# A change to a kernel

A Trainium2 kernel in raw Bass. Each change is traced through the code before it is run; then its result is given, and at the end why.

## The inputs

From the reference program:

~~~python
D_MODEL = 2048
BATCH = 1
SEQ = 256
DEPTH = 1
CTX_LEN = 256
GRID_W = 64
EPS = 1e-6
N_MOD = 6
CONV_DIM = 2048
CONV_WIDTH = 31
DN_HEADS = 16
DN_DK = 128
DN_DV = 128
DN_QK = DN_HEADS * DN_DK
DN_V = DN_HEADS * DN_DV
SHORT_CONV = 5
CHUNK = 64
PEER_HEADS = 8
PEER_KEYS = 128
PEER_EXPERTS = PEER_KEYS * PEER_KEYS
PEER_QDIM = 256
PEER_HALF = PEER_QDIM // 2
PEER_TOPK = 16
PEER_BLOCK = 128
COL_GLU = 2 * CONV_DIM
COL_QKV = 2 * DN_QK + DN_V
COL_Z = DN_V
COL_AB = 4 * DN_HEADS
COL_BR = 2 * D_MODEL
IN_COLS = COL_GLU + COL_QKV + COL_Z + COL_AB + COL_BR
BRANCH_WIDTH = 1024
N_BRANCH = 3
A_HEADS = 8
A_KEY = 128
A_VAL = BRANCH_WIDTH // A_HEADS
A_FDIM = A_HEADS * A_KEY
A_CHUNK = 64
B_HEADS = 8
B_HDIM = BRANCH_WIDTH // B_HEADS
B_CONV = 4
B_C = 8.0
C_HDIM = 64
C_HEADS = BRANCH_WIDTH // C_HDIM
C_GROUPS = 2
C_STATE = 128
C_CONV = 4
C_CHUNK = 128
C_CONV_DIM = BRANCH_WIDTH + 2 * C_GROUPS * C_STATE
IN_COLS_2 = sum(SPLITS)
_first_inputs = second_inputs
def setup_inputs(seed=0):
    out = dict(first_inputs(seed))
    for name, value in second_inputs(seed + 1).items():
        if name != "x":
            out[name + "_2"] = value
    return out
def setup_inputs(seed=0):
    import zlib
    import numpy as np
    out = dict(_drawn_inputs(seed))
    spreads = {}
    factors = {'conv_b': 3.73,
     'conv_ln_g': 2.973,
     'conv_ln_b': 5.666,
     'dn_norm_g': 3.004,
     'ssd_d_2': 28.961}
    for name, (base, spread) in spreads.items():
        noise = np.random.default_rng([zlib.crc32(name.encode()), seed]).standard_normal(out[name].shape)
        drawn = base * np.exp(spread * noise) if base else spread * noise
        out[name] = jnp.asarray(drawn.astype(out[name].dtype))
    for name, factor in factors.items():
        out[name] = (out[name] * factor).astype(out[name].dtype)
    return out
~~~

## The kernel

This version passes the check below. Parts that the changes do not touch are left out, as marked.

~~~python
import concourse.bass as bass
from concourse import mybir
from contextlib import ExitStack
P = 128
D = 2048
KT = D // P
L = 256
EPS = 1e-6
SLOTS = 4
HEADS = 16
SHORT = 5
WIDTH = 31
# ... lines 13 to 31 left out
def flat(ap):
    return ap.rearrange("p s c -> p (s c)")
class Core:
# ... lines 35 to 37 left out
        sem = lambda name: ctx.enter_context(nc.semaphore(name))
        at = -(-nc.sbuf_base // 32) * 32
# ... lines 40 to 47 left out
        self.mod_x, self.mod_c = sb("mod_x", [P, 96]), sb("mod_c", [P, 32])
        self.gain1, self.gain2 = sb("gain1", [P, 32]), sb("gain2", [P, 16])
        self.eps, self.neg_a = sb("eps", [P, 2]), sb("neg_a", [P, 1])
        self.gst = sb("gst", [P, 4, 2])[:]
        self.norm_cols = sb("norm_cols", [P, 48])
        self.ps = [ctx.enter_context(nc.psum_tensor(f"bank{b}", [P, 512], F32)) for b in range(8)]
# ... lines 54 to 59 left out
        self.tile_done, self.tile_out = sem("tile_done"), sem("tile_out")
        self.tokens_in, self.taps_in, self.eps_set = sem("tokens_in"), sem("taps_in"), sem("eps_set")
        self.raw_loaded = [sem(f"weights_in_raw{r}") for r in range(2)]
        self.hi_done, self.lo_done, self.half_done = sem("weights_hi"), sem("weights_lo"), sem("half_multiplied")
# ... lines 64 to 73 left out
    def sem(self, stage, name):
        if stage not in self.stage_sems:
            taken = self.stage_sems[stage] = []
            def finish():
                self.nc.clear_and_free_semaphores(taken)
                self.nc.all_engine_barrier()
            stage.callback(finish)
        self.stage_sems[stage].append(self.nc.alloc_semaphore(name))
        return self.stage_sems[stage][-1]
    def t(self, slot, n):
        return self.arena[:, slot:slot + n, :]
    def r(self, slot, n):
        return self.rounded[slot // 4][:, slot % 4:slot % 4 + n, :]
# ... lines 87 to 156 left out
        def evacuate(eng):
            with eng.Fori(0, groups) as g:
                for r in range(SLOTS):
                    eng.wait_ge(k.tile_done, g * SLOTS + (s0 + r + 1))
                    evac(eng, g * SLOTS + r, k.ps[r][:, 0:n]).then_inc(k.tile_out, 1)
# ... lines 162 to 230 left out
        sem = k.raw_loaded[r] if following is None else k.slot_loaded[r]
# ... lines 232 to 297 left out
def first_stage(k, w, following, side_sync):
# ... lines 299 to 305 left out
    RING = 6
# ... lines 307 to 309 left out
    piece = lambda n: flat(k.t(96 + 8 * (n % RING), 8))
# ... lines 311 to 316 left out
    both = k.silu_c[:].rearrange("p (b t) -> p t b", b=2)
# ... lines 318 to 320 left out
    with ExitStack() as stage:
        sem = lambda n: k.sem(stage, f"first_{n}")
# ... lines 323 to 326 left out
        squared, added, summed, root, inverse, normed = (sem(n) for n in (
# ... lines 328 to 411 left out
        def _(act):
# ... lines 413 to 421 left out
            def context(t):
                act.activation(tile(48, t), tokens(t)[:, L:2 * L], ACT.Identity, bias=k.mod_c[:, t:t + 1],
                               scale=k.gain1[:, KT + t:KT + t + 1]).then_inc(c_done, 1)
            def evacuate(j):
                act.wait_ge(k.half_done, 2 * (s + j + 1))
                act.wait_ge(c_done, j // 2 + 1)
                act.activation(tile(GATE, j), k.ps[j % 4][:, 0:L], ACT.Sigmoid).then_inc(k.tile_out, 1)
# ... lines 429 to 446 left out
            for t in range(KT):
                act.wait_ge(normed, t + 1)
                act.activation(k.r(HI + t, 1)[:, 0, :], tokens(t)[:, 0:L], ACT.Identity, bias=k.mod_x[:, t:t + 1],
                               scale=k.gain1[:, t:t + 1]).then_inc(h_high, 1)
# ... lines 451 to 534 left out
def grid_conv_side(k):
# ... lines 536 to 539 left out
    piece = lambda p: flat(k.t(160 + 8 * (p % 2), 8))
    sums = [flat(k.t(176 + 2 * a, 2)) for a in range(2)]
# ... lines 542 to 608 left out
        at = COL_AT["b_mod"][0] + 32
# ... lines 610 to 621 left out
def channel_norm(k, name, tile, tiles, per_sum, n, scale, bias, tmp0, before=None, after=None, beside=None):
    nc = k.nc
    tmp = lambda r: k.t(tmp0 + 2 * r, 2).rearrange("p s c -> p (s c)")[:, 0:n]
    sums = 4 // per_sum
    bank = (lambda r: k.ps[r]) if per_sum == 1 else (lambda r: k.ps[0])
    nafter = 2 if after is not None else 1
    with ExitStack() as stage:
        sem = lambda s: k.sem(stage, f"{name}_{s}")
        activated, squared, summed, root, inverse, scaled = (sem(s) for s in (
# ... lines 631 to 661 left out
        def _(act):
            with act.Fori(0, tiles // 4) as g:
# ... lines 664 to 666 left out
                for r in range(sums):
                    act.wait_ge(summed, g * sums + (r + 1))
                    act.activation(tmp(r), bank(r * per_sum)[:, 0:n], ACT.Sqrt, bias=bias,
                                   scale=scale).then_inc(root, 1)
# ... lines 671 to 699 left out
def query_stage(k, w, hi, lo, w_next):
# ... lines 701 to 708 left out
    with ExitStack() as stage:
        sem = lambda n: k.sem(stage, f"query_{n}")
        summed, meaned, centred, squared, added, step, silued = (sem(n) for n in (
# ... lines 712 to 752 left out
            def evacuate(j):
                act.wait_ge(k.half_done, 2 * (s + j + 1))
                act.copy(k.t(160 + j, 1)[:, 0, :], k.ps[j % 4][:, 0:L]).then_inc(k.tile_out, 1)
# ... lines 756 to 803 left out
def conv_stage(k, w, following3, scratch):
# ... lines 805 to 820 left out
    with ExitStack() as stage:
        sem = lambda n: k.sem(stage, f"conv_{n}")
# ... lines 823 to 826 left out
        sq_done, summed, pick_set, split_high, split_low = (sem(n) for n in (
            "squared", "summed", "pick_set", "split_high", "split_low"))
        root, inverse, norm_out = ([sem(f"{n}_{m}") for m in ("keys", "queries")] for n in ("root", "inverse", "norm_out"))
# ... lines 830 to 902 left out
        def _(pe):
            def sums(first, last):
                for n in range(first, last):
                    if n == 0:
                        pe.wait_ge(pick_set, 2)
                    pe.wait_ge(sq_done, n + 1)
                    h, out = (n, k.ps[7][0:HEADS, :]) if n < HEADS else (n - HEADS, k.ps[4][0:HEADS, 0:L])
                    pe.matmul(out, one_row(h), flat(square(n)), start=(h == 0), stop=(h == HEADS - 1)).then_inc(summed, 1)
# ... lines 911 to 957 left out
        def _(act):
            def evacuate(j):
                act.wait_ge(tile_ready, j + 1)
                act.copy(k.t(64 + j, 1)[:, 0, :], k.ps[j % 4][:, 0:L]).then_inc(tile_kept, 1)
# ... lines 962 to 976 left out
            for t in range(KT):
                act.wait_ge(ln_scaled, t + 1)
                act.activation(x(t), x(t), ACT.Silu, bias=k.col("ln_b")[:, t:t + 1],
                               scale=k.col("ln_g")[:, t:t + 1]).then_inc(ln_done, 1)
# ... lines 981 to 1119 left out
        at = slice(32 * b, 32 * b + 32)
# ... lines 1121 to 1135 left out
def delta_prepare(k, w, hi, lo, slot_of, following3, scratch):
# ... lines 1137 to 1162 left out
    with ExitStack() as stage:
        sem = lambda n: k.sem(stage, f"prep_{n}")
# ... lines 1165 to 1262 left out
        def _(act):
# ... lines 1264 to 1268 left out
            def evacuate(j):
                act.wait_ge(k.half_done, 2 * (s + j + 1))
                if j == 0:
                    act.wait_ge(k.spilled, 80)
                if j == 24:
                    act.wait_ge(k.last_spilled, 16)
                if j == 32:
                    for b in range(2):
                        act.wait_ge(m_out[b], 16 * HEADS // 2)
                        act.wait_ge(aq_out[b], 16 * HEADS // 2)
                act.activation(k.t(slot_of(j), 1)[:, 0, :], k.ps[j % 4][:, 0:L],
                               ACT.Sigmoid if j >= 32 else ACT.Copy).then_inc(k.tile_out, 1)
            def gates(q):
                act.wait_ge(k.tile_out, e0 + 4 * q + 4)
# ... lines 1283 to 1295 left out
            def differences(h, d):
# ... lines 1297 to 1299 left out
                for c in range(CHUNKS):
                    ins = act.activation(e[h % 2][:, d, c, :], grow[h % 2][:, d, c, :], ACT.Relu,
                                         bias=percol(k.gsum, h, c, d), scale=-1.0)
                if d == 1:
                    ins.then_inc(relu_done, 1)
            def decays(h, d):
                act.wait_ge(relu_done, h + 1)
                for c in range(CHUNKS):
                    ins = act.activation(e[h % 2][:, d, c, :], e[h % 2][:, d, c, :], ACT.Exp,
                                         bias=lnbeta(h, c, d), scale=-1.0)
# ... lines 1310 to 1362 left out
        def _(dve):
            def low(j, q):
                dve.wait_ge(k.hi_done, 2 * (s + j) + q + 1)
                dve.tensor_tensor(k.staged(1, q), k.raw(j % 2)[:, q * 1024:(q + 1) * 1024], k.staged(0, q),
                                  ALU.subtract).then_inc(k.lo_done, 1)
            def differences(h):
# ... lines 1369 to 1371 left out
                for d in range(2):
                    ins = dve.tensor_tensor(e[h % 2][:, d], gsum4[:, :, d, h:h + 1].broadcast_to([P, CHUNKS, P]),
                                            grow[h % 2][:, d], ALU.subtract)
                ins.then_inc(diff_done, 1)
            def matrices(h):
# ... lines 1377 to 1380 left out
                kk = k.ps[4 + h % 2][:].unsqueeze(1).broadcast_to([P, 2, 512])
                dve.scalar_tensor_tensor(out=wide(m_[h % 2]), in0=kk, scalar=-1.0, in1=wide(e[h % 2]), op0=ALU.mult,
                                         op1=ALU.mult).then_inc(n_done, 1)
            def attention(h):
                dve.wait_ge(eg_done, h + 1)
                q = query(h).rearrange("p c t -> p (c t)").unsqueeze(1).broadcast_to([P, 2, L])
                qk = k.ps[6 + h % 2][:, 0:L].unsqueeze(1).broadcast_to([P, 2, L])
# ... lines 1388 to 1395 left out
            def substitute():
                for n in range(4):
                    v = blk[n % 2].rearrange("p (i j) -> p i j", j=32)
                    dve.wait_ge(zeroed, n + 1)
                    for i in range(30):
# ... lines 1401 to 1406 left out
                        dve.tensor_tensor(p, v[:, r, t:t + 1].broadcast_to([P, nr, ncol]),
                                          v[:, t:t + 1, c].broadcast_to([P, nr, ncol]), ALU.mult).then_inc(sub_step, 1)
# ... lines 1409 to 1445 left out
def delta_scan(k, y_slot, gate_slot, z_slot, hi_slot, lo_slot, scratch):
    nc = k.nc
    four = lambda ap: ap.rearrange("p (c t) -> p c t", t=P)
    both = lambda ap: ap.rearrange("p (d c t) -> p d c t", d=2, t=P)
    flat4 = lambda ap: ap.rearrange("p c t -> p (c t)")
    at = lambda slot, n: flat(k.t(slot, n))
# ... lines 1452 to 1456 left out
    USES = 10
# ... lines 1458 to 1467 left out
    bank = lambda b: four(k.ps[b][:])
    S, O = (0, 1), (2, 3)
    o = lambda h: k.t(lo_slot + h, 1)[:, 0, :]
    square, root = k.t(194, 1)[:, 0, :], k.t(195, 1)[:, 0, :]
    W0, W1, X5, T0, T1, Y5, Z5, X6, N, Z6 = range(10)
    sums = lambda h: k.ps[4 + (USES * (h + 1) + (N if h + 1 < HEADS else W0)) % 4][:, 0:L]
# ... lines 1474 to 1479 left out
    col = lambda ap, h, d: ap.rearrange("p (c d h) -> p c d h", c=CHUNKS, d=2)[:, :, d, h:h + 1].broadcast_to([P, CHUNKS, P])
# ... lines 1481 to 1483 left out
    with ExitStack() as stage:
        sem = lambda n: k.sem(stage, f"dn_{n}")
# ... lines 1486 to 1490 left out
        tr_ready, ksc_done, kneg_done, vtok_done, w_ready, o_ready, o_kept, gated = (sem(n) for n in (
            "turned", "k_scaled", "k_negated", "v_kept", "w_ready", "o_ready", "o_kept", "gated"))
        squared, summed, rooted, inverted, o_gated, normed, o_high, o_low = (sem(n) for n in (
# ... lines 1494 to 1568 left out
        def _(pe):
# ... lines 1570 to 1676 left out
            def norm_sums(h):
                pe.wait_ge(squared, h + 1)
# ... lines 1679 to 1682 left out
                pe.matmul(sums(h), k.ones[:], square, start=True, stop=True).then_inc(summed, 1)
# ... lines 1684 to 1716 left out
        def _(act):
            def vnew(h, s):
                for d in range(2):
                    act.wait_ge(new_ready[d], 4 * h + s + 1)
                    act.copy(vn[d], bank(S[d])[:, 1, :]).then_inc(vn_done[d], 1)
            def values(n):
# ... lines 1723 to 1726 left out
                act.copy(vtok[n % 2], ahead(n, T1)).then_inc(vtok_done, 1)
            def x5_out(n):
# ... lines 1729 to 1731 left out
                act.copy(x5, ahead(n, X5)).then_inc(x5_kept, 1)
            def x6_out(n):
# ... lines 1734 to 1736 left out
                act.copy(x6, ahead(n, X6)).then_inc(x6_kept, 1)
            def z5_out(n):
# ... lines 1739 to 1743 left out
                for b in (0, 2):
                    act.copy(invt[n % 2][quarter(b), 0, :, quarter(b + 1)], z[quarter(b), :, quarter(b + 1)])
                act.copy(r6[quarter(2), :, quarter(3)], z[quarter(2), :, quarter(3)]).then_inc(z5_kept[0], 1)
            def z6_out(n):
                act.wait_ge(z6_ready, n + 1)
                act.copy(invt[n % 2][LOW, 0, :, HIGH], ahead(n, Z6)[LOW, :, HIGH]).then_inc(z6_kept[0], 1)
            def squares(h):
                act.wait_ge(o_kept, 2 * (h + 1))
                if h > 0:
                    act.wait_ge(summed, h)
                act.activation(square, o(h), ACT.Square).then_inc(squared, 1)
            def roots(h):
                act.wait_ge(summed, h + 1)
                if h > 0:
                    act.wait_ge(normed, h)
                act.activation(root, sums(h), ACT.Sqrt, bias=k.eps[:, 0:1], scale=1.0 / P).then_inc(rooted, 1)
            def high(h):
                act.wait_ge(normed, h + 1)
                act.activation(k.r(hi_slot + h, 1)[:, 0, :], o(h), ACT.Copy).then_inc(o_high, 1)
# ... lines 1763 to 1793 left out
        def _(dve):
            def scaled(n, dst, table, done):
# ... lines 1796 to 1843 left out
            def inverse(h):
                dve.wait_ge(rooted, h + 1)
                dve.reciprocal(root, root).then_inc(inverted, 1)
            def gate(h):
                dve.wait_ge(squared, h + 1)
                dve.scalar_tensor_tensor(out=o(h), in0=o(h), scalar=k.col("dn_g"), in1=k.t(z_slot + h, 1)[:, 0, :],
                                         op0=ALU.mult, op1=ALU.mult).then_inc(o_gated, 1)
            def normalize(h):
                dve.wait_ge(inverted, h + 1)
                dve.wait_ge(o_gated, h + 1)
                dve.tensor_tensor(o(h), o(h), root, ALU.mult).then_inc(normed, 1)
            def low(h):
                dve.wait_ge(o_high, h + 1)
                dve.tensor_tensor(k.r(lo_slot + h, 1)[:, 0, :], o(h), k.r(hi_slot + h, 1)[:, 0, :],
                                  ALU.subtract).then_inc(o_low, 1)
# ... lines 1859 to 1863 left out
            scaled(0, kneg, k.negegc, kneg_done)
            scaled(0, ksc[0], k.kdec, ksc_done)
            for h in range(HEADS):
# ... lines 1867 to 1873 left out
                if n < HEADS:
                    scaled(n, ksc[n % 2], k.kdec, ksc_done)
                new_state(h, 1)
                if n < HEADS:
                    y5_out(n)
                    scaled(n, kneg, k.negegc, kneg_done)
# ... lines 1880 to 1888 left out
                if 1 <= h < 5:
                    q = h - 1
                    if q == 0:
                        dve.wait_ge(y_in, 16)
                    dve.tensor_tensor(k.t(y_slot + 4 * q, 4), k.t(y_slot + 4 * q, 4), k.t(gate_slot + 4 * q, 4),
                                      ALU.mult).then_inc(gated, 1)
            normalize(HEADS - 2)
            gate(HEADS - 1)
            low(HEADS - 2)
            inverse(HEADS - 1)
            normalize(HEADS - 1)
            low(HEADS - 1)
def elementwise(k, name, ops):
    with ExitStack() as stage:
        finished = k.sem(stage, f"{name}_finished")
        block = stage.enter_context(k.nc.Block())
        @block.vector
        def _(dve):
            for op in ops:
                op(dve).then_inc(finished, 1)
def output_stage(k, weights, o_hi, o_lo, br_slot, y_slot, x_slot, following3, x_saved):
    nc = k.nc
    s, e0 = k.raws, k.evacs
    tiles = 48
    halves = 2 * tiles
    w = lambda j: weights[j // 16][j % 16]
# ... lines 1915 to 1925 stand in the diff
            sp.dma_start(k.t(x_slot, 16), k.i["x"]).then_inc(x_in, 16)
            for j in range(2, tiles):
                sp.wait_ge(k.lo_done, 2 * (s + j - 2) + 2)
                sp.dma_start(k.raw(j % 2), w(j)).then_inc(k.raw_loaded[j % 2], 16)
                if j in (36, 38, 40, 42):
                    c = (j - 36) * 2
                    sp.wait_ge(x_done, KT)
                    sp.dma_start(x_saved[:, c:c + 4], k.t(X1 + c, 4)).then_inc(k.saved, 16)
                if j == 43:
                    sp.wait_ge(k.half_done, 2 * (s + 32))
                    sp.dma_start(flat(k.t(KEYS, 8)), k.i["peer_keys"]).then_inc(k.keys_in, 16)
                    sp.dma_start(k.iota, k.i["cst"][:, 256 + 16 * P:256 + 17 * P]).then_inc(k.keys_in, 16)
            load_next(k, sp, None, following3, s + tiles)
            sp.wait_ge(k.saved, 64)
        @block.tensor
        def _(pe):
            def sums(m):
                pe.wait_ge(squared, m + 1)
                for tt in range(2):
                    mm = pe.matmul(k.ps[4 + tt][:, 0:1], tile(SQ, m % 4)[:, tt * P:(tt + 1) * P], k.ones[:, 0:1],
                                   start=(m == 0), stop=(m == KT - 1))
                mm.then_inc(summed, 1)
            def spread_row():
                pe.wait_ge(inverted, 1)
                for tt in range(2):
                    mm = pe.matmul(k.ps[6][:, tt * P:(tt + 1) * P], inverse[:, tt:tt + 1].broadcast_to([P, P]), k.ident[:],
                                   start=True, stop=True)
# ... lines 1953 to 1982 stand in the diff
                if q == 0:
                    act.wait_ge(k.raw_loaded[j % 2], 16 * ((s + j) // 2) + 16)
                act.wait_ge(k.half_done, 2 * (s + j) + q - 1)
                act.activation(k.staged(0, q), k.raw(j % 2)[:, q * 1024:(q + 1) * 1024], ACT.Copy).then_inc(k.hi_done, 1)
            def merged_high(m):
                act.wait_ge(merged, m + 1)
                act.activation(k.r(M_HI + m, 1), k.t(M_LO + m, 1), ACT.Copy).then_inc(m_high, 1)
            def square(m):
                act.wait_ge(x_done, m + 1)
# ... lines 1992 to 2023 stand in the diff
            def low(j, q):
                dve.wait_ge(k.hi_done, 2 * (s + j) + q + 1)
                dve.tensor_tensor(k.staged(1, q), k.raw(j % 2)[:, q * 1024:(q + 1) * 1024], k.staged(0, q),
                                  ALU.subtract).then_inc(k.lo_done, 1)
            def merge(m):
                dve.wait_ge(k.half_done, 2 * (s + m + 1))
                dve.tensor_tensor(tile(br_slot, m), k.ps[m % 4][:, 0:L], tile(br_slot, m), ALU.mult).then_inc(k.tile_out, 1)
                dve.wait_ge(k.tile_out, e0 + m + 1)
                dve.tensor_tensor(tile(br_slot, m), tile(br_slot, m), tile(y_slot, m), ALU.add).then_inc(merged, 1)
            def merged_low(m):
                dve.wait_ge(m_high, m + 1)
                dve.tensor_tensor(k.r(M_LO + m, 1), k.t(M_LO + m, 1), k.r(M_HI + m, 1), ALU.subtract).then_inc(m_low, 1)
            def residual(m):
                if m == 0:
                    dve.wait_ge(x_in, 16)
                dve.wait_ge(k.half_done, 2 * (s + 16 + m + 1))
# ... lines 2040 to 2065 stand in the diff
TOPK = 16
def expert_input(k, u, hi, lo, q_slot, key_slot, score_slot, w_slot, acts_dram, v):
    nc = k.nc
    s, e0 = k.raws, k.evacs
    tiles = u.shape[0]
    UNITS = 2 * PEER_HEADS
    CHOOSE, TURN, PLACE = 56, 4, 64
    LAST = CHOOSE + TURN + PLACE
    row = lambda slot: k.t(slot, 1)[:, 0, :]
    keys = flat(k.t(key_slot, 8)).rearrange("p (f h n) -> p f h n", f=2, h=PEER_HEADS)
    scores = flat(k.t(score_slot, 16))
    i1, i2, wrow = row(197), row(198), row(199)
    i1t, i2t, wt = row(192), row(193), row(194)
    hot1, hot2 = (row(196 + m).rearrange("p (t n) -> p t n", n=P) for m in range(2))
    weights = k.t(w_slot, P)
    spare = w_slot + 32
    early, late = (lambda r: row(spare + r % 2)), (lambda r: row(198 + r % 2))
    work = [(193, 194, 196), (spare + 2, spare + 3, spare + 4)]
    with ExitStack() as stage:
        sem = lambda n: k.sem(stage, f"peer_{n}")
        scored, copied, step, tail, exp_done, turned, columns, hots, placed, hots_read, kept = (sem(n) for n in (
            "scored", "scores_copied", "select_step", "softmax_step", "softmax_exp", "turned", "columns", "one_hots",
            "weights_placed", "one_hots_read", "weights_kept"))
        block = stage.enter_context(nc.Block())
        @block.sync
        def _(sp):
# ... lines 2092 to 2095 left out
            def spill(t0, g, r, buffer):
                sp.wait_ge(k.tile_out, g * SLOTS + (e0 + t0 + r + 1))
# ... lines 2098 to 2115 left out
            for r in range(SLOTS):
                sp.wait_ge(k.act_out[r % 2], 32)
                sp.dma_start(row(192 + r), acts_dram[r]).then_inc(k.act_in[r], 16)
# ... lines 2119 to 2124 left out
        def _(pe):
# ... lines 2126 to 2137 left out
            def half(t0, g, r, q, first):
                if q == 0 and not first:
                    pe.wait_ge(k.tile_out, g * SLOTS + (e0 + t0 + r - 3))
# ... lines 2141 to 2148 left out
                mm.then_inc(k.half_done, 1)
# ... lines 2150 to 2188 left out
        def _(act):
            def high(t0, g, r, q):
                if q == 0:
                    act.wait_ge(k.raw_loaded[r % 2], g * 32 + (16 * ((s + t0 + r) // 2) + 16))
                act.wait_ge(k.half_done, g * (2 * SLOTS) + (2 * (s + t0 + r) + q - 1))
                act.activation(k.staged(0, q), k.raw(r % 2)[:, q * 1024:(q + 1) * 1024], ACT.Copy).then_inc(k.hi_done, 1)
            def evacuate(t0, g, r, buffer, first=False):
                act.wait_ge(k.half_done, g * (2 * SLOTS) + 2 * (s + t0 + r + 1))
                if not first:
                    act.wait_ge(k.act_out[r % 2], g * 32 + 16 * ((t0 + r) // 2))
                act.activation(buffer(r), k.ps[r % 4][:, 0:L], ACT.Gelu_apprx_tanh).then_inc(k.tile_out, 1)
            def scores_kept(first):
                for b in range(first, first + 4):
                    act.wait_ge(scored, b + 1)
                    act.copy(scores[:, b * 512:(b + 1) * 512], k.ps[4 + b % 4][:]).then_inc(copied, 1)
            def keep(g, r):
                act.wait_ge(hots_read, g * (2 * SLOTS) + (2 * r + 2))
                at = bass.ds(g * SLOTS * 4 + 4 * r, 4)
                act.copy(weights[:, :, at].rearrange("p n t -> p t n"),
# ... lines 2208 to 2235 left out
            for r in range(SLOTS):
# ... lines 2237 to 2239 left out
                if r == 0:
                    act.wait_ge(tail, 1)
                    act.activation(wrow, row(194), ACT.Exp).then_inc(exp_done, 1)
            for m, dst in enumerate((i1t, i2t, wt)):
                act.wait_ge(turned, m + 1)
                act.copy(dst, k.ps[4 + m][:, 0:L]).then_inc(columns, 1)
# ... lines 2246 to 2256 left out
        def _(dve):
            def low(t0, g, r, q):
                dve.wait_ge(k.hi_done, g * (2 * SLOTS) + (2 * (s + t0 + r) + q + 1))
                dve.tensor_tensor(k.staged(1, q), k.raw(r % 2)[:, q * 1024:(q + 1) * 1024], k.staged(0, q),
                                  ALU.subtract).then_inc(k.lo_done, 1)
            count = [0]
            def choose(n):
                cand, eq, small = (row(slot) for slot in work[n % 2])
# ... lines 2265 to 2300 left out
                yield after(dve.tensor_tensor(cand.rearrange("p (a b) -> p a b", b=TOPK),
                                              value[:, 0, :].unsqueeze(2).broadcast_to([P, TOPK, TOPK]),
                                              value[:, 1, :].unsqueeze(1).broadcast_to([P, TOPK, TOPK]), ALU.add), .43)
# ... lines 2304 to 2310 left out
                for f, dst in enumerate((i1, i2)):
                    ready()
                    yield after(dve.tensor_tensor(eq3, partf[:, f, :].unsqueeze(2).broadcast_to([P, TOPK, TOPK]),
                                                  k.iota[:, 0:TOPK].unsqueeze(1).broadcast_to([P, TOPK, TOPK]),
                                                  ALU.is_equal), .43)
                    ready()
                    yield after(dve.tensor_tensor(eq3, eq3, indexf[:, f, :].unsqueeze(1).broadcast_to([P, TOPK, TOPK]),
# ... lines 2318 to 2341 left out
            e3 = row(194).rearrange("p (u j) -> p u j", j=TOPK)
            total = row(196)[:, 208:224]
            low(CHOOSE, 0, 0, 0)
            dve.wait_ge(step, count[0])
            dve.tensor_tensor(e3, w3, w3[:, :, 0:1].broadcast_to([P, 16, TOPK]), ALU.subtract).then_inc(tail, 1)
# ... lines 2347 to 2353 left out
            dve.tensor_tensor(w3, w3, total.unsqueeze(2).broadcast_to([P, 16, TOPK]), ALU.mult).then_inc(tail, 1)
# ... lines 2355 to 2358 left out
            def one_hots(g, r, q, first):
# ... lines 2360 to 2365 left out
                dve.tensor_tensor(hot2, k.iota.unsqueeze(1).broadcast_to([P, 2, P]),
                                  i2t[:, at].unsqueeze(2).broadcast_to([P, 2, P]), ALU.is_equal).then_inc(hots, 1)
# ... lines 2368 to 2380 left out
def expert_output(k, v, act_slot, acts_dram, x_slot, gate, x_saved, following3, sum_slot, scaled_slot):
# ... lines 2382 to 2388 left out
    with ExitStack() as stage:
        added, weighted, a_high, a_low, x_in, kept, kept2, turned = (k.sem(stage, f"expert_{n}") for n in (
            "added", "acts_weighted", "acts_high", "acts_low", "x_in", "tokens0_kept", "tokens1_kept", "turned"))
        ytok = lambda tt: flat(k.t(act_slot + 8 * tt, 8))
        cols_set, squared, square_read, scaled_done = (k.sem(stage, f"expert_{n}") for n in (
            "norm_cols", "squared", "square_read", "scaled"))
        both, ones_gains = k.norm_cols[:, 0:16], k.norm_cols[:, 16:48].rearrange("p (m c) -> p m c", c=2)
        total = lambda m: k.t(sum_slot + m, 1)[:, 0, :]
        scaled = lambda m: k.t(scaled_slot + m, 1)[:, 0, :]
# ... lines 2398 to 2400 left out
        def _(pool):
# ... lines 2402 to 2405 left out
            for m in range(KT):
                pool.wait_ge(added, m + 1)
                pool.tensor_tensor(scaled(m), total(m), both[:, m:m + 1].broadcast_to([P, L]), ALU.mult).then_inc(scaled_done, 1)
        @block.sync
        def _(sp):
# ... lines 2411 to 2423 left out
            sp.dma_start(k.t(x_slot, KT), x_saved).then_inc(x_in, 16)
# ... lines 2425 to 2434 left out
        def _(pe):
            def group(g, first, last):
                for r in range(SLOTS):
                    pe.wait_ge(a_low, g * SLOTS + (r + 1))
                    for q in range(2):
# ... lines 2440 to 2448 left out
                        mm.then_inc(k.half_done, 1)
            def sums(m):
                if m == 0:
                    pe.wait_ge(kept2, 4)
                    pe.wait_ge(cols_set, 3)
                pe.wait_ge(squared, m + 1)
                for tt in range(2):
                    mm = pe.matmul(k.ps[6 + tt][:, 0:2], square(m)[:, tt * P:(tt + 1) * P], ones_gains[:, m, :],
                                   start=(m == 0), stop=(m == KT - 1))
                mm.then_inc(square_read, 1)
# ... lines 2459 to 2462 left out
            for m in range(KT):
# ... lines 2464 to 2470 left out
                if m >= 4:
                    sums(m - 4)
            for m in range(KT - 4, KT):
                sums(m)
        @block.scalar
        def _(act):
            def group(g, first):
                for r in range(SLOTS):
                    if not (first and r < 2):
                        act.wait_ge(k.half_done, g * (2 * SLOTS) + (2 * (s + r) - 2))
                    act.wait_ge(weighted, g * SLOTS + (r + 1))
                    act.activation(part(0, r), acts(r), ACT.Copy).then_inc(a_high, 1)
# ... lines 2483 to 2487 left out
            act.wait_ge(k.half_done, 2 * (s + tiles))
            for b in range(4):
                act.copy(ytok(0)[:, 512 * b:512 * b + 512], k.ps[b][:]).then_inc(kept, 1)
            for m in range(KT):
# ... lines 2492 to 2494 left out
                act.activation(square(m), total(m), ACT.Square).then_inc(squared, 1)
        @block.vector
        def _(dve):
# ... lines 2498 to 2501 left out
            def group(g, last, first=False):
                for r in range(SLOTS):
# ... lines 2504 to 2506 left out
                    dve.tensor_tensor(part(1, r), acts(r), part(0, r), ALU.subtract).then_inc(a_low, 1)
# ... lines 2508 to 2516 left out
            dve.wait_ge(k.half_done, 2 * (s + tiles))
            for b in range(4):
                dve.tensor_copy(ytok(1)[:, 512 * b:512 * b + 512], k.ps[4 + b][:]).then_inc(kept2, 1)
            dve.wait_ge(x_in, 16)
# ... lines 2521 to 2532 left out
def dt_product(k, h_slot):
    H = 16
    with ExitStack() as stage:
# ... lines 2536 to 2549 left out
        def _(act):
            act.wait_ge(dt_ready, 1)
            act.copy(k.dt_raw[0:H, :], k.ps[0][0:H, 0:L]).then_inc(kept, 1)
F_AT, BX_AT, Q_AT, I_AT, XBC_AT, ZA_AT, BZ_AT, CZ_AT = 64, 72, 80, 88, 96, 108, 116, 124
# ... lines 2554 to 2557 left out
def mixers(k, w, hi, lo, following3, sum_slot, hi_slot, lo_slot, x_saved):
# ... lines 2559 to 2565 left out
    fs, t1s, keys, sums = F_AT, 148, 132, 140
# ... lines 2567 to 2576 left out
    level_mask = lambda l: (k.ident if l < 0 else masks[:, l, :]).unsqueeze(1).broadcast_to([P, 4, P])
# ... lines 2578 to 2604 left out
    with ExitStack() as stage:
        sem = lambda n: k.sem(stage, f"mix_{n}")
# ... lines 2607 to 2610 left out
        rgw_in, lam_a, lam_v, rg_conv, gated, sig, rg_a, rg_x, rg_r, rg_th, rg_root, rg_u, rg_h, rg_out = (sem(n) for n in (
            "rg_weights_in", "lam_act", "lam_dve", "rg_conv", "rg_gates_ready", "rg_sigmoids", "rg_act", "rg_x", "rg_r",
            "rg_th", "rg_root", "rg_u", "rg_h", "rg_out"))
        masks_in, turned, vtok_done, diff_done, e_done, qk_done, scored, masked, summed, off_ready, off_done, o_ready, o_done = (
            sem(n) for n in ("masks_in", "turned", "vtok_done", "diff_done", "e_done", "qk_done", "scored", "masked",
                             "summed", "off_ready", "off_done", "o_ready", "o_done"))
        z_silu, x_silu, ssd_conv, xs_turned, xdt_done, cb_ready, cb_done, row_ready, row_diff, row_exp, lm_done, y_ready, y_done = (
            sem(n) for n in ("z_silu", "x_silu", "ssd_conv", "xs_turned", "xdt_done", "cb_ready", "cb_done", "row_ready",
# ... lines 2619 to 2623 left out
        n_act, n_dve, row_set, scaled, h_high, h_low, wdt_in, wdt_high, wdt_low, dt_ready, final_done, x_out = (sem(n) for n in (
# ... lines 2625 to 2627 left out
        def have(eng, j):
            eng.wait_ge(k.tile_out, e0 + j + 1)
# ... lines 2630 to 2649 left out
        def _(pool):
            pool.memset(one, 1.0).then_inc(ones_set, 1)
            for i in range(28):
                pool.wait_ge(masked, 4 + i + 1)
                if i >= 4:
                    pool.wait_ge(summed, i - 3)
                pool.tensor_tensor(diag[:, i % 4, :], diag[:, i % 4, :], tmp[i % 2], ALU.add).then_inc(summed, 1)
        @block.tensor
        def _(pe):
# ... lines 2659 to 2670 left out
            def rg_gates(p):
# ... lines 2672 to 2682 left out
                mm.then_inc(gated, 1)
# ... lines 2684 to 2777 left out
            def spread(dst, src):
# ... lines 2779 to 2846 left out
        def _(act):
# ... lines 2848 to 2852 left out
            def evacuate(j):
                act.wait_ge(k.half_done, 2 * (s + j + 1))
                if j == 16:
                    act.wait_ge(x_out, 16)
                func = ACT.Sigmoid if j >= BEFORE_GATES + PLAIN_GATES else ACT.Copy
                act.activation(place(j), k.ps[j % 4][:, 0:L], func).then_inc(k.tile_out, 1)
# ... lines 2859 to 2885 left out
            def sigmoids(p, b):
# ... lines 2887 to 2890 left out
                for m, (dst, bias) in enumerate(((rs, "ba"), (igs, "bx"))):
                    act.activation(tile(dst, h), k.ps[4 + 2 * (p % 2) + b][:, m * L:(m + 1) * L], ACT.Sigmoid,
                                   bias=k.col(bias)[:, h:h + 1]).then_inc(sig, 1)
# ... lines 2894 to 3311 left out
def branch_outputs(k, w, x_slot, x_saved, gain, out):
# ... lines 3313 to 3321 left out
    with ExitStack() as stage:
        sem = lambda n: k.sem(stage, f"final_{n}")
        x_in, gated, added, squared, prescaled, summed, root, inverted, row_ready, scaled, stored = (sem(n) for n in (
# ... lines 3325 to 3339 left out
        def _(pe):
            def sums(m):
                pe.wait_ge(squared, m + 1)
                for tt in range(2):
                    mm = pe.matmul(k.ps[4 + tt][:, 0:1], tile(SQ, m % 4)[:, tt * P:(tt + 1) * P], k.ones[:, 0:1],
                                   start=(m == 0), stop=(m == KT - 1))
                mm.then_inc(summed, 1)
# ... lines 3347 to 3370 left out
        def _(act):
# ... lines 3372 to 3381 left out
            def prescale(m):
                act.wait_ge(squared, m + 1)
                act.activation(x(m), x(m), ACT.Identity, scale=gain[:, m:m + 1]).then_inc(prescaled, 1)
# ... lines 3385 to 3391 left out
            for tt in range(2):
                act.wait_ge(summed, KT)
                act.activation(inverse[:, tt:tt + 1], k.ps[4 + tt][:, 0:1], ACT.Sqrt, bias=k.eps[:, 0:1],
                               scale=1.0 / D).then_inc(root, 1)
# ... lines 3396 to 3398 left out
        def _(dve):
# ... lines 3400 to 3429 left out
            row = k.ps[6][:, 0:L].unsqueeze(1).broadcast_to([P, 4, L])
# ... lines 3431 to 3474 left out
def _weights(w, kt=KT):
# ... lines 3476 to 3558 left out
~~~

## The check

Each version is built for the chip and then run in the instruction-level simulator with its race detector on. The run must end, and the outputs must be finite and agree with the reference within bounds. A version can fail by a data race, a semaphore race, a deadlock, NaN or inf, wrong values, a read of memory that it has not written, or a refusal by the build. The simulator fills memory that was never written with NaN and refuses most reads of bytes that still belong to an earlier tile. The race detector takes semaphore waits and drains, with what follows from them, as order. Queue order serves between TensorE's matmuls and transposes, except in the row-tile case below; on another engine it does not order a compute instruction's write after an earlier compute instruction's read, whatever the distance. It also counts as data races, when nothing orders them, two engines on one PSUM bank and 32-partition quadrant, reads included; two matmuls from different row tiles of one tiling mode into one bank and quadrant; and two Pool instructions in which different Q7 cores both read or both write the same 16 partitions, the cores being counted from each operand's start partition. A wait on an engine's compute instruction covers its earlier compute instructions. Most reads of SBUF or PSUM bytes last written under another tensor's name are refused, padding included.

## Change 1, to the kernel above

~~~diff
--- before.py
+++ after.py
@@ -1915,11 +1915,21 @@
     tile = lambda slot, j: k.t(slot + j, 1)[:, 0, :]
     M_HI, M_LO, X1, T_HI, T_LO, SQ, Q, KEYS = 96, 64, 80, 32, 48, 112, 64, 104
     inverse = k.gst[:, 0, :]
+    WIDE = L + 2
+    UH_AT, UL_AT = (116, 120, 124, 128, 132, 136), (140, 144, 148, 152, 156, 176)
+    piece = lambda at, n: flat(k.r(at[n], 4))[:, 0:3 * WIDE].rearrange("p (k c) -> p k c", c=WIDE)
+    u_hi, u_lo = ((lambda m, at=at: piece(at, m // 3)[:, m % 3, :]) for at in (UH_AT, UL_AT))
+    shift_of = lambda n: k.mod_x[:, 48 + 3 * n:48 + min(KT, 3 * n + 3)].unsqueeze(2).broadcast_to([P, min(KT - 3 * n, 3), 2])
+    shift_at = lambda at, n: piece(at, n)[:, 0:min(KT - 3 * n, 3), L:WIDE]
+    row = tile(192, 0)
+    shifted = k.norm_cols[:, 0:KT]
     with ExitStack() as stage:
         sem = lambda n: k.sem(stage, f"outs_{n}")
-        x_in, gated, merged, m_high, m_low, x_done, squared, spread, summed, root, inverted, row_ready, scaled, t_high, t_low = (
-            sem(n) for n in ("x_in", "gated", "merged", "m_high", "m_low", "x_done", "squared", "prescaled", "summed", "root",
+        x_in, gated, merged, m_high, m_low, x_done, squared, summed, root, inverted, row_ready, scaled, t_high, t_low = (
+            sem(n) for n in ("x_in", "gated", "merged", "m_high", "m_low", "x_done", "squared", "summed", "root",
                              "inverted", "row_ready", "scaled", "t_high", "t_low"))
+        u_high, u_low, shift_high, shift_low, row_kept, q_scaled, shift_kept = (sem(n) for n in (
+            "u_high", "u_low", "shift_high", "shift_low", "row_kept", "q_scaled", "shift_kept"))
         block = stage.enter_context(nc.Block())
         @block.sync
         def _(sp):
@@ -1953,30 +1963,33 @@
                 mm.then_inc(row_ready, 1)
             for i in range(halves):
                 j, q = i // 2, i % 2
-                if i == 64:
-                    sums(14)
-                    sums(15)
-                    spread_row()
                 if q == 0 and j >= 4:
                     pe.wait_ge(k.tile_out, e0 + j - 3)
                 pe.wait_ge(k.lo_done, 2 * (s + j) + q + 1)
                 hi, lo = ((lambda kt: k.r(o_hi + kt, 1)[:, 0, :]), (lambda kt: k.r(o_lo + kt, 1)[:, 0, :])) if j < 16 else (
                     (lambda kt: k.r(M_HI + kt, 1)[:, 0, :]), (lambda kt: k.r(M_LO + kt, 1)[:, 0, :])) if j < 32 else (
-                    (lambda kt: k.r(T_HI + kt, 1)[:, 0, :]), (lambda kt: k.r(T_LO + kt, 1)[:, 0, :]))
-                out = k.ps[j % 4][:, 0:L]
+                    u_hi, u_lo)
+                out = k.ps[j % 4][:, 0:L if j < 32 else WIDE]
                 for m in range(8):
                     wh, wl = (k.staged(p, q)[:, m * P:(m + 1) * P] for p in range(2))
                     kt = 8 * q + m
                     if j == 16:
                         pe.wait_ge(m_low, kt + 1)
                     if j == 32:
-                        pe.wait_ge(t_low, kt + 1)
+                        if kt == 0:
+                            pe.wait_ge(shift_low, 6)
+                        pe.wait_ge(u_low, kt + 1)
                     pe.matmul(out, wh, hi(kt), start=(kt == 0), stop=False)
                     pe.matmul(out, wh, lo(kt), start=False, stop=False)
                     mm = pe.matmul(out, wl, hi(kt), start=False, stop=(kt == KT - 1))
                 mm.then_inc(k.half_done, 1)
                 if 37 <= i < 64 and i % 2:
                     sums((i - 37) // 2)
+                if i == 65:
+                    sums(14)
+                    sums(15)
+                if i == 67:
+                    spread_row()
         @block.scalar
         def _(act):
             def high(j, q):
@@ -1992,32 +2005,47 @@
                 if m >= 4:
                     act.wait_ge(summed, m - 3)
                 act.activation(tile(SQ, m % 4), tile(X1, m), ACT.Square).then_inc(squared, 1)
-            def prescale(m):
-                act.activation(tile(T_LO, m), tile(X1, m), ACT.Identity, scale=k.gain2[:, m:m + 1]).then_inc(spread, 1)
+            def rounded_high(m):
+                act.wait_ge(x_done, m + 1)
+                act.activation(u_hi(m)[:, 0:L], tile(X1, m), ACT.Identity, scale=k.gain2[:, m:m + 1]).then_inc(u_high, 1)
+            def token_high(m):
+                act.wait_ge(scaled, m + 1)
+                act.activation(k.r(T_HI + m, 1)[:, 0, :], tile(T_LO, m), ACT.Identity,
+                               bias=k.mod_x[:, 48 + m:49 + m]).then_inc(t_high, 1)
             def evacuate(m):
                 act.wait_ge(k.half_done, 2 * (s + 32 + m + 1))
-                act.activation(tile(Q, m), k.ps[m % 4][:, 0:L], ACT.Copy).then_inc(k.tile_out, 1)
+                act.wait_ge(q_scaled, m + 1)
+                act.activation(shifted[:, m:m + 1], k.ps[m % 4][:, L:L + 1], ACT.Copy).then_inc(shift_kept, 1)
+                act.wait_ge(shift_kept, m + 1)
+                act.activation(tile(Q, m), tile(Q, m), ACT.Identity, bias=shifted[:, m:m + 1]).then_inc(k.tile_out, 1)
             for i in range(halves):
                 high(i // 2, i % 2)
                 if i % 2 == 0 and 4 <= i < 36:
                     merged_high((i - 4) // 2)
+                if 24 <= i < 30:
+                    act.activation(shift_at(UH_AT, i - 24), shift_of(i - 24), ACT.Copy).then_inc(shift_high, 1)
                 if i % 2 == 0 and 36 <= i < 66:
                     square((i - 36) // 2)
-                if i % 2 and 37 <= i < 66:
-                    prescale((i - 37) // 2)
+                    rounded_high((i - 36) // 2)
                 if i == 65:
+                    rounded_high(15)
                     square(15)
+                if i == 67:
+                    act.wait_ge(summed, KT)
                     for tt in range(2):
-                        act.wait_ge(summed, KT)
                         act.activation(inverse[:, tt:tt + 1], k.ps[4 + tt][:, 0:1], ACT.Sqrt, bias=k.eps[:, 0:1],
                                        scale=1.0 / D).then_inc(root, 1)
-                    prescale(15)
-                    for m in range(KT):
-                        act.wait_ge(scaled, m // 4 + 1)
-                        act.activation(k.r(T_HI + m, 1)[:, 0, :], tile(T_LO, m), ACT.Identity,
-                                       bias=k.mod_x[:, 48 + m:49 + m]).then_inc(t_high, 1)
-                if i >= 67 and i % 2:
-                    evacuate((i - 67) // 2)
+                if i == 69:
+                    act.wait_ge(row_ready, 1)
+                    act.copy(row, k.ps[6][:, 0:L]).then_inc(row_kept, 1)
+                if i == 71:
+                    evacuate(0)
+                    evacuate(1)
+                if 71 <= i < 71 + KT:
+                    token_high(i - 71)
+                if i % 2 == 0 and 72 <= i < 95:
+                    evacuate((i - 68) // 2)
+            evacuate(14)
             evacuate(15)
         @block.vector
         def _(dve):
@@ -2040,26 +2068,54 @@
                 dve.scalar_tensor_tensor(out=tile(X1, m), in0=k.ps[m % 4][:, 0:L], scalar=k.mod_x[:, m + 32:m + 33],
                                          in1=tile(x_slot, m), op0=ALU.mult, op1=ALU.add).then_inc(x_done, 1)
                 dve.nop().then_inc(k.tile_out, 1)
+            def rounded_low(m):
+                dve.wait_ge(u_high, m + 1)
+                dve.scalar_tensor_tensor(out=u_lo(m)[:, 0:L], in0=tile(X1, m), scalar=k.gain2[:, m:m + 1],
+                                         in1=u_hi(m)[:, 0:L], op0=ALU.mult, op1=ALU.subtract).then_inc(u_low, 1)
+            def token(m):
+                dve.scalar_tensor_tensor(out=tile(T_LO, m), in0=tile(X1, m), scalar=k.gain2[:, m:m + 1], in1=row,
+                                         op0=ALU.mult, op1=ALU.mult).then_inc(scaled, 1)
+            def token_low(m):
+                dve.wait_ge(t_high, m + 1)
+                dve.scalar_tensor_tensor(out=k.r(T_LO + m, 1)[:, 0, :], in0=tile(T_LO, m), scalar=k.mod_x[:, 48 + m:49 + m],
+                                         in1=k.r(T_HI + m, 1)[:, 0, :], op0=ALU.add, op1=ALU.subtract).then_inc(t_low, 1)
+            def query_scaled(m):
+                dve.wait_ge(k.half_done, 2 * (s + 32 + m + 1))
+                dve.tensor_tensor(tile(Q, m), k.ps[m % 4][:, 0:L], row, ALU.mult).then_inc(q_scaled, 1)
             for i in range(halves):
+                if i == 65:
+                    residual(15)
                 low(i // 2, i % 2)
                 if i % 2 and 3 <= i < 35:
                     merge((i - 3) // 2)
                 if i % 2 == 0 and 4 <= i < 36:
                     merged_low((i - 4) // 2)
-                if i % 2 and 35 <= i < 67:
+                if 26 <= i < 32:
+                    dve.wait_ge(shift_high, i - 25)
+                    dve.tensor_tensor(shift_at(UL_AT, i - 26), shift_of(i - 26), shift_at(UH_AT, i - 26),
+                                      ALU.subtract).then_inc(shift_low, 1)
+                if i % 2 and 35 <= i < 65:
                     residual((i - 35) // 2)
+                if i % 2 and 37 <= i < 65:
+                    rounded_low((i - 37) // 2)
+                if i == 64:
+                    rounded_low(14)
                 if i == 65:
+                    rounded_low(15)
+                if i == 67:
                     dve.wait_ge(root, 2)
                     dve.reciprocal(inverse, inverse).then_inc(inverted, 1)
-                    dve.wait_ge(row_ready, 1)
-                    dve.wait_ge(spread, KT)
-                    row = k.ps[6][:, 0:L].unsqueeze(1).broadcast_to([P, 4, L])
-                    for c in range(4):
-                        dve.tensor_tensor(k.t(T_LO + 4 * c, 4), k.t(T_LO + 4 * c, 4), row, ALU.mult).then_inc(scaled, 1)
-                        for m in range(4 * c, 4 * c + 4):
-                            dve.wait_ge(t_high, m + 1)
-                            dve.scalar_tensor_tensor(out=k.r(T_LO + m, 1)[:, 0, :], in0=tile(T_LO, m), scalar=k.mod_x[:, 48 + m:49 + m],
-                                                     in1=k.r(T_HI + m, 1)[:, 0, :], op0=ALU.add, op1=ALU.subtract).then_inc(t_low, 1)
+                if i == 70:
+                    dve.wait_ge(row_kept, 1)
+                    query_scaled(0)
+                    query_scaled(1)
+                if i % 2 and 71 <= i < 96:
+                    query_scaled((i - 67) // 2)
+                if 70 <= i < 70 + KT:
+                    token(i - 70)
+                if 72 <= i < 72 + KT:
+                    token_low(i - 72)
+            query_scaled(15)
     k.raws += tiles
     k.evacs += tiles
 PEER_HEADS = 8
~~~

### Trace

1. Hunks in order.
 - Names: u pieces at slots 116–139 (high) and 140–159, 176–179 (low), each 3 x 258 columns of `k.r(at[n], 4)`. `row` is slot 192 and `shifted` is `norm_cols[:, 0:16]`.
 - Semaphores: `spread` goes; seven new ones arrive.
 - PE: j≥32 multiplies `u_hi`/`u_lo` at width 258. `sums(14)`, `sums(15)` move after i=65, `spread_row` after i=67.
 - ACT: `prescale` goes; `rounded_high`, shift columns, `row` copy, two-part `evacuate` and spread-out `token_high` arrive.
 - DVE: `rounded_low`, shift lows, `token`, `token_low`, `query_scaled`; `residual(15)` moves ahead of `low(32,1)`.

2. Shapes. Each piece takes 774 of 1024 floats. `m // 3` runs 0..5, so six slots per list match. n=5 gives `min(16-15, 3)` = 1 column, `mod_x[:, 63:64]`, and the destination is also 1 x 2. All starts are multiples of 4, so `k.r` stays within one rounded tensor. The output is 258 x 4 = 1032 bytes, within one 2048-byte bank.

3. Is every column of a moving operand written under the rounded name? Columns 0..255 come from `rounded_high(m)` and `rounded_low(m)`, columns 256..257 from `shift_at`, all through `k.r`. ACT writes shift highs at i=24..29. DVE at i=26 waits `shift_high` 1, at i=31 waits 6. PE waits `shift_low` 6 at kt=0, which covers the highs transitively, and `u_low` kt+1, which covers `u_high`. The 250 padding floats are not read.

4. Coverage of m. `rounded_high`: even i 36..64 gives 0..14, then 15 at i=65. `rounded_low`: odd i 37..63 gives 0..13, 14 at i=64, 15 at i=65. `residual`: odd i 35..63 gives 0..14, 15 at i=65. `sums`: odd i 37..63 gives 0..13, then 14 and 15. Each occurs once and in order.

5. Can the crossing at i=64/65 lock?
 - DVE i=64 waits `u_high` 15. ACT i=64 supplies it after `x_done` 15, from DVE i=63. `square(14)` wants `summed` 11, while PE has `sums(13)` after i=63.
 - DVE i=65 starts with `residual(15)`, needing half_done 2s+64, met by PE i=63. ACT i=65 does `high(32,1)` on that same count, then `rounded_high(15)` on `x_done` 16. DVE performs `low(32,1)` and then `rounded_low(15)`.
 - PE i=64 needs tile_out e0+29 (16 merges, 13 residuals), `u_low` 8 and lo_done 2s+65. PE i=65 needs `u_low` 16. No arrow points back.

6. Norm. PE i=65 ends with `summed` 16. ACT i=67 passes `high(33,1)` on half_done 2s+66, then `summed`, then `root` 2. DVE i=67 inverts; PE after i=67 waits `inverted`, having lo_done 2s+68 from DVE's `low(33,1)` before the root wait. ACT i=69 passes `high(34,1)` on half_done 2s+68, incremented before `spread_row`, then copies bank 6 after `row_ready`. DVE i=70 waits `row_kept`. No cycle arises.

7. Query drain.
 - DVE i=70: `query_scaled(0)` needs 2s+66, `(1)` needs 2s+68. PE at i=68, 69 (j=34) needs e0+31, already given; j=35 needs e0+32, from `residual(15)`.
 - ACT i=71: `evacuate(0)`, `evacuate(1)`, then `token_high(0)` on `scaled` 1 from DVE i=70. PE i=72 (j=36) needs e0+33, from `evacuate(0)`.
 - Middle, i=81: `query_scaled(7)` needs 2s+80, PE i=79; ACT i=82 does `evacuate(7)`; PE i=86 (j=43) needs e0+40, exactly that.
 - End: DVE i=95 does 14, then 15 after the loop; ACT i=94 does 13, then 14 and 15. tile_out totals 16+16+16 = 48, matching `k.evacs += tiles`.

8. Bank conflicts. DVE reads `ps[m % 4]` columns 0..255, then ACT reads column 256 only after `q_scaled` m+1. PE reuses the bank at j=m+4 after tile_out, which follows both reads. DVE meanwhile can read another query's bank, a different one until PE refills this bank. Banks 4, 5 are read after `summed` 16 and bank 6 after `row_ready`; PE does not write them again here.

9. The nop increment. Does `dve.nop().then_inc(k.tile_out, 1)` release bank 3 too soon? The increment on this trailing nop is no completion signal, as the Trainium skill's PSUM page warns. Before writing bank 3 at j=35, PE also waits lo_done 2(s+35)+1. That increment is attached to a tensor op issued later than `residual(15)`, and a wait on an engine's compute instruction covers its earlier compute instructions. The ACT increment e0+33 follows `q_scaled`, behind the nops in DVE order, so counts do not mix.

10. Same-engine dependences. `evacuate` reads `shifted` after waiting `shift_kept` m+1. `token_low(m)` overwrites T_LO after `t_high`, which followed ACT's read and DVE's `scaled`. `rounded_low` reads X1 behind `u_high`, hence behind `x_done`. Q occupies 64..79, the old M_LO; half_done 2s+66 orders DVE's writes after PE's reads and the ACT reads behind them. Token i ranges 70..85, 71..86 and 72..87 keep each wait one trip behind.

11. Token and query values. Query is (W·(x·gain))·row + W·shift, since row depends on the token only. Column 256 gives W·shift in its high and low parts. Tokens are x·gain·row + shift. The hi/lo split covers the new operands equally.

12. Operand rules. `query_scaled` has one PSUM input; `token` has none. ACT and DVE write SBUF here, all operands start at partition 0, and no GpSimd op touches PSUM. `mod_x[:, 48:64]` and `gain2` are prepared in lines left out, as are the call's `o_hi`, `o_lo`, `x_slot` and `y_slot`. Whether 116..159, 176..179 or 192 still hold live data at i=24 or i=69 cannot be read. The low list skips 160..175, leaving a gap of sixteen slots. KEYS 104..111, SQ 112..115, T 32..63 and X1 80..95 do not meet the new slots.

13. Weighing. No printed line shows a cycle, an unordered pair, a missing write or a wrong formula. The riskiest access is PE reading the 258-wide pieces, closed by `pe.wait_ge(shift_low, 6)` with `pe.wait_ge(u_low, kt + 1)`. The main remaining risk is overlap of the new slots with unseen placements. The forecast is a pass.

Verdict before the run: it passes the check (chance of passing: 77 in 100).

### Result

The version passed the check. It also gave the right result on a Trainium2 chip.

## Why change 1 passed

A near version failed with a data race:

~~~text
PsumBankConflict: PSUM bank conflict (core 0): Activation READ(bank0) and the earlier DVE READ(bank0) both use PSUM bank 0, partitions 0-31, and nothing orders them: the earlier instruction is DVE instruction #2294 and engine Activation is only synchronized with DVE instructions through #2292.
Prior Instruction I-19192 : DVE TensorTensor wait:S[half_multiplied]>=258 out=[dt.float32@arena_set+16384:[[51200, 128], [1, 256]]] in=[dt.float32@bank0_set:[[512, 128], [1, 256]], dt.float32@arena_set+49152:[[51200, 128], [1, 256]]] op=AluOpType.mult  update:S[outs_q_scaled]++1
[cut]
~~~

From that version to this one:

~~~diff
--- before.py
+++ after.py
@@ -2015,7 +2015,7 @@
             def evacuate(m):
                 act.wait_ge(k.half_done, 2 * (s + 32 + m + 1))
+                act.wait_ge(q_scaled, m + 1)
                 act.activation(shifted[:, m:m + 1], k.ps[m % 4][:, L:L + 1], ACT.Copy).then_inc(shift_kept, 1)
                 act.wait_ge(shift_kept, m + 1)
-                act.wait_ge(q_scaled, m + 1)
                 act.activation(tile(Q, m), tile(Q, m), ACT.Identity, bias=shifted[:, m:m + 1]).then_inc(k.tile_out, 1)
             for i in range(halves):
~~~

Each query tile is now read out of its PSUM bank by two engines. In `query_scaled(m)` DVE reads columns 0 to 255 of `k.ps[m % 4]`, and in `evacuate(m)` ACT reads column 256 of the same bank. Both wait for the same count of `k.half_done`, which orders each read after PE but not the two reads against each other. `act.wait_ge(q_scaled, m + 1)`, placed before the copy into `shifted`, makes ACT wait until DVE's read has completed.

The near version had that wait after the copy. Its message names a DVE `TensorTensor` on bank 0 that waits `half_multiplied` 258, writes the arena at 16384 (slot 64 at 256 elements a slot) and reads it at 49152 (slot 192, `row`). That is `query_scaled(0)`, since 2s + 66 = 258 gives s = 96. The ACT read of bank 0 is likely the copy of column 256. ACT was synchronized with DVE only through #2292, before #2294.

The rule is that two engines must not use one bank and quadrant unordered, reads included. It stands in the check's statement, the message and the Trainium skill's PSUM page, which reports reads against reads raising `PSUM_COLLISION`. The near version on a chip: not run.

PE reuses the bank only after ACT's last `k.tile_out` increment, which follows both reads.

The trace in hindsight. Step 8 decided it: it says ACT reads column 256 "only after `q_scaled` m+1", the very ordering the near version lacked. Recounted: `query_scaled(7)` waits 2s+80, PE i=86 waits e0+40, and `k.tile_out` gains 48. One slip stands in step 8: for query m, written at j = 32 + m, PE reuses the bank at j = m + 36, as step 7 counts it, and not at j = m + 4. The ordering it states holds all the same. Step 12 left open whether slots 116 to 159, 176 to 179 and 192 still hold live data, because the callers are left out. The pass in the simulator and the right result on the chip settle that for this configuration. The contents of `gain2` and `mod_x` also rested on left-out lines.

To carry over. When a change splits the read-out of one PSUM bank between two engines that read the same 32-partition quadrant, check that the second engine's wait on the first stands before its own first read of that bank and quadrant, even where the columns differ and both only read.
